# A change to a kernel

A Trainium2 kernel in raw Bass. Each change is traced through the code before it is run; then its result is given, and at the end why.

## The inputs

From the reference program:

~~~python
D_MODEL = 2048
BATCH = 1
SEQ = 256
DEPTH = 2
DEC_BATCH = 8
DEC_SEQ = 8
PAST_LEN = 2048
PAGE_SIZE = 128
N_A_LAYERS = DEPTH // 2
N_B_LAYERS = DEPTH - N_A_LAYERS
HEAD_SIZE_A = 64
N_HEADS_A = D_MODEL // HEAD_SIZE_A
D_DECAY_LORA = max(32, int(round(1.8 * math.sqrt(D_MODEL) / 32)) * 32)
D_AAA_LORA = max(32, int(round(1.8 * math.sqrt(D_MODEL) / 32)) * 32)
HEAD_DIM_B = 128
N_HEADS_B = D_MODEL // HEAD_DIM_B
Q_BLOCK = 128
RMS_EPS = 1e-6
LNX_EPS = 64e-5
kernel_name = "rwkv7_yoco_stickbreaking_step"
_drawn_inputs = setup_inputs
def setup_inputs(seed: int = 0) -> dict:
    key = jax.random.key(seed)
    ks = jax.random.split(key, 32)
    f32 = jnp.float32
    D = D_MODEL
    nrm = lambda i, shape: jax.random.normal(ks[i], shape, f32)
    n_pages = PAST_LEN // PAGE_SIZE
    n_used = DEC_BATCH * n_pages
    n_pool = n_used + max(1, n_used // 4)
    page_table = jax.random.permutation(ks[6], n_pool)[:n_used].reshape(DEC_BATCH, n_pages).astype(jnp.int32)
    return {
        "x_prompt": nrm(0, (BATCH, SEQ, D)),
        "x_sample": nrm(1, (DEC_BATCH, DEC_SEQ, D)),
        "state_shift": nrm(2, (N_A_LAYERS, DEC_BATCH, D)),
        "state_wkv": 0.1 * nrm(3, (N_A_LAYERS, DEC_BATCH, N_HEADS_A, HEAD_SIZE_A, HEAD_SIZE_A)),
        "cache_k": nrm(4, (n_pool, PAGE_SIZE, N_HEADS_B, HEAD_DIM_B)),
        "cache_v": nrm(5, (n_pool, PAGE_SIZE, N_HEADS_B, HEAD_DIM_B)),
        "page_table": page_table,
        "a_norm": 1.0 + 0.02 * nrm(7, (N_A_LAYERS, D)),
        "a_mu": jax.random.uniform(ks[8], (N_A_LAYERS, 6, D), f32),
        "a_w_rkvg": nrm(9, (N_A_LAYERS, 4, D, D)) * D ** -0.5,
        "a_w0": jax.random.uniform(ks[10], (N_A_LAYERS, D), f32, minval=-3.0, maxval=1.0),
        "a_w1": nrm(11, (N_A_LAYERS, D, D_DECAY_LORA)) * D ** -0.5,
        "a_w2": nrm(12, (N_A_LAYERS, D_DECAY_LORA, D)) * 0.1 * D_DECAY_LORA ** -0.5,
        "a_a0": 0.1 * nrm(13, (N_A_LAYERS, D)),
        "a_a1": nrm(14, (N_A_LAYERS, D, D_AAA_LORA)) * D ** -0.5,
        "a_a2": nrm(15, (N_A_LAYERS, D_AAA_LORA, D)) * 0.1 * D_AAA_LORA ** -0.5,
        "a_k_k": 0.85 + 0.05 * nrm(16, (N_A_LAYERS, D)),
        "a_k_a": 1.0 + 0.05 * nrm(17, (N_A_LAYERS, D)),
        "a_r_k": 0.1 * nrm(18, (N_A_LAYERS, N_HEADS_A, HEAD_SIZE_A)),
        "a_lnx_g": 1.0 + 0.02 * nrm(19, (N_A_LAYERS, D)),
        "a_lnx_b": 0.02 * nrm(20, (N_A_LAYERS, D)),
        "a_w_o": nrm(21, (N_A_LAYERS, D, D)) * D ** -0.5,
        "kv_norm": 1.0 + 0.02 * nrm(22, (D,)),
        "w_kv": nrm(23, (D, 2 * D)) * D ** -0.5,
        "b_norm": 1.0 + 0.02 * nrm(24, (N_B_LAYERS, D)),
        "b_w_qg": nrm(25, (N_B_LAYERS, D, 2 * D)) * D ** -0.5,
        "b_logit_bias": jax.random.uniform(ks[28], (N_B_LAYERS, N_HEADS_B), f32, minval=-10.0, maxval=-4.0),
        "b_w_o": nrm(26, (N_B_LAYERS, D, D)) * D ** -0.5,
        "final_norm": 1.0 + 0.02 * nrm(27, (D,)),
    }
def setup_inputs(seed=0):
    import zlib
    import numpy as np
    out = dict(_drawn_inputs(seed))
    spreads = {}
    factors = {'a_w1': 5.793,
     'a_w2': 5.987,
     'a_k_k': 3.556,
     'a_lnx_g': 6.903,
     'a_lnx_b': 6.741,
     'kv_norm': 2.827,
     'b_norm': 8.0,
     'final_norm': 2.828}
    for name, (base, spread) in spreads.items():
        noise = np.random.default_rng([zlib.crc32(name.encode()), seed]).standard_normal(out[name].shape)
        drawn = base * np.exp(spread * noise) if base else spread * noise
        out[name] = __import__('jax').numpy.asarray(drawn.astype(out[name].dtype))
    for name, factor in factors.items():
        out[name] = (out[name] * factor).astype(out[name].dtype)
    return out
~~~

## The kernel

This version passes the check below. Parts that the changes do not touch are left out, as marked.

~~~python
import math
from contextlib import ExitStack
import concourse.bass as bass
from concourse import mybir
F32 = mybir.dt.float32
F32R = mybir.dt.float32r
I32 = mybir.dt.int32
ALU = mybir.AluOpType
ACT = mybir.ActivationFunctionType
P = 128
D = 2048
NM = D // P
SEQ, NB, TS = 256, 8, 8
TOK = SEQ + NB * TS
LORA = 96
# ... lines 16 to 22 left out
VECS = ["a_norm", "kv_norm", "b_norm", "final_norm", "mu0", "mu1", "mu2", "mu3", "mu4", "mu5",
        "w0", "a0", "k_k", "k_a", "r_k", "lnx_g", "lnx_b"]
VEC = {n: i for i, n in enumerate(VECS)}
# ... lines 26 to 36 left out
def weight_buffers(nc, ctx, c_):
    def sb(name, shape):
        return ctx.enter_context(nc.sbuf_tensor(c_.name(name), shape, F32))
    c_.wraw = sb("wraw", [P, 4, QC, GW])
    c_.stage = sb("stage", [P, 4, TOK])
    c_.sig = sb("sig", [P, 4, TOK])
    c_.xtmp = sb("xtmp", [P, 2, 4, TOK])
    c_.xsq = c_.xtmp[:, 0]
    c_.rs = sb("rs", [P, TOK])
def x_buffers(nc, ctx, c_):
    c_.xhi = ctx.enter_context(nc.sbuf_tensor(c_.name("xhi"), [P, NM, TOK], F32R))
    c_.xlo = ctx.enter_context(nc.sbuf_tensor(c_.name("xlo"), [P, NM, TOK], F32R))
# ... lines 49 to 56 left out
def store_group(c_, sp, n, grp, g_all, spilled):
    sp.wait_ge(c_.evacuated, 4 * g_all + 4 + LEAD)
    dst = c_.spill[SP_I[PROJ[n]]].rearrange("m p t -> p m t")[:, bass.ds(4 * grp, 4), :]
    sp.dma_start(dst, c_.stage[:]).then_inc(c_.stored, 16)
# ... lines 61 to 101 left out
def act_split(c_, act, g_all, q):
# ... lines 103 to 111 left out
    act.activation(c_.whi[:, q % 2], c_.wraw[:, q], ACT.Copy).then_inc(c_.whi_ready, 1)
def dve_split(c_, dve, g_all, q):
    dve.wait_ge(c_.whi_ready, 4 * g_all + q + 1)
    dve.tensor_tensor(c_.wlo[:, q % 2], c_.wraw[:, q], c_.whi[:, q % 2],
                      ALU.subtract).then_inc(c_.wlo_ready, 1)
def act_gate(c_, act, n, g_all):
    if n is None or PROJ[n] not in GATED:
        return
    for m in range(4):
        act.wait_ge(c_.bank_full, 4 * g_all + m + 1)
        act.wait_ge(c_.evacuated, 4 * g_all + m - 3 + LEAD)
        act.activation(c_.sig[:, m], c_.psP[:, m, 0:TOK], ACT.Sigmoid).then_inc(c_.sig_ready, 1)
def dve_evacuate(c_, dve, n, g_all, grp):
# ... lines 125 to 127 left out
    for m in range(4):
# ... lines 129 to 137 left out
        if name in GATED:
            before = 16 * sum(PROJ[i] in GATED for i in range(n))
            dve.wait_ge(c_.sig_ready, before + 4 * grp + m + 1)
            dve.tensor_tensor(c_.stage[:, m], ps, c_.sig[:, m], ALU.mult).then_inc(c_.evacuated, 1)
        else:
            dve.tensor_copy(c_.stage[:, m], ps).then_inc(c_.evacuated, 1)
def act_x_quarter(c_, act, j, q):
    act.wait_ge(c_.xtmp_ready, 4 * (j + 1))
    act.activation(c_.xhi[:, 4 * q:4 * q + 4], c_.xtmp[:, j % 2], ACT.Copy).then_inc(c_.xhi_ready, 1)
# ... lines 147 to 151 left out
def dve_x_low(c_, dve, j, q):
    dve.wait_ge(c_.xhi_ready, j + 1)
    dve.tensor_tensor(c_.xlo[:, 4 * q:4 * q + 4], c_.xtmp[:, j % 2], c_.xhi[:, 4 * q:4 * q + 4],
                      ALU.subtract).then_inc(c_.x_ready, 1)
def dve_x_quarter(c_, dve, j, q, source):
    dve_x_tmp(c_, dve, j, q, source)
    dve_x_low(c_, dve, j, q)
def act_projection(c_, act, n, prev, roll=None, rolled=None, first=None):
# ... lines 160 to 174 left out
    group(g0, prev, g0 - 1, before_1=last_quarter if rolled is not None else None,
          first=first)
    with act.Fori(1, 3) as grp:
        group(grp + g0, n, grp + g0 - 1)
    def roll_quarter(q):
        wait_chunk_used(c_, act, g0 + 3, q)
        act_x_quarter(c_, act, roll + q, q)
    group(g0 + 3, n, g0 + 2, after=roll_quarter if roll is not None else None)
def dve_projection(c_, dve, n, prev, roll=None, rolled=None, source=None, source_now=None, first=None):
    g0 = 4 * n
    for q in range(4):
        if first is not None:
            dve_x_quarter(c_, dve, first + q, q, source_now)
        dve_split(c_, dve, g0, q)
        if q == 0:
            dve_evacuate(c_, dve, prev, g0 - 1, 3)
            if rolled is not None:
                dve_x_quarter(c_, dve, rolled + 3, 3, source_now)
# ... lines 193 to 197 left out
    for q in range(4):
        dve_split(c_, dve, g0 + 3, q)
        if q == 0:
            dve_evacuate(c_, dve, n, g0 + 2, 2)
        if roll is not None and q >= 1:
# ... lines 203 to 209 stand in the diff
    for m in range(NM):
        pe.wait_ge(c_.sq_ready, NM * j + m + 1)
        pe.matmul(c_.psN[:, 0:TOK], c_.ones[:], c_.xsq[:, m % 2], start=(m == 0),
                  stop=(m == NM - 1)).then_inc(c_.sq_summed, 1)
def norm_rsqrt_act(c_, act, j):
# ... lines 215 to 221 stand in the diff
        v = VEC[gain] * NM + m
        return dve.scalar_tensor_tensor(out=out, in0=c_.resT[:, m], scalar=c_.vec[:, v:v + 1],
                                        in1=c_.rs[:], op0=ALU.mult, op1=ALU.mult)
    return source
def mixed(c_, p):
    def source(dve, out, m):
        v = VEC[f"mu{p}"] * NM + m
        return dve.scalar_tensor_tensor(out=out, in0=c_.delta[:, m], scalar=c_.vec[:, v:v + 1],
                                        in1=c_.hT[:, m], op0=ALU.mult, op1=ALU.add)
    return source
def opening(nc, c_, a):
    with ExitStack() as ctx:
        def sb(name, shape, dt=F32):
# ... lines 235 to 290 stand in the diff
                               base=0, pattern=[[-1, P]], channel_multiplier=1).then_inc(ident_made, 1)
        @block.vector
        def _(dve):
            dve.memset(c_.ones[:], 1.0).then_inc(const_made, 1)
# ... lines 295 to 391 stand in the diff
                    k = NM * j + m
                    last = pe.matmul(psL[0:LORA, j, 0:TOK], w1[:, j, m], c_.xtmp[:, (k // 4) % 2, k % 4],
                                     start=(m == 0), stop=(m == NM - 1))
                    last.then_inc(mix_used, 1)
            for j in range(2):
                pe.wait_ge(low_ready, j + 1)
                for m in range(NM):
# ... lines 399 to 405 stand in the diff
    c_.wlo = ctx.enter_context(nc.sbuf_tensor(c_.name("wlo"), [P, 2, QC, GW], F32R))
    c_.psP = ctx.enter_context(nc.psum_tensor(c_.name("psP"), [P, 4, 512], F32))
def mixing_projections(nc, c_, a):
    with ExitStack() as ctx:
# ... lines 410 to 412 left out
        def _(pool):
            make_masks(c_, pool)
        @block.sync
        def _(sp):
# ... lines 417 to 421 left out
        def _(pe):
            for n in range(4):
                pe_projection(c_, pe, n, 4 * n)
        @block.scalar
# ... lines 426 to 432 stand in the diff
            dve.sem_inc(c_.evacuated, LEAD)
            dve.sem_inc(c_.stored, 1)
# ... lines 435 to 441 stand in the diff
        self.sem, self.names, self.n, self.seen = sem, {x: i for i, x in enumerate(names)}, len(names), 0
    def wait(self, eng, name, it):
# ... lines 444 to 448 left out
HS = 64
# ... lines 450 to 454 left out
v.Bz t.abT v.D v.F t.akT v.AK t.Dt a.Dt g.ID g.BpP g.BpS t.Vn a.Vn t.D2 a.D2 t.rbT v.RB t.D2t
# ... lines 456 to 471 left out
    while any(place is not None for place, _ in ahead):
# ... lines 473 to 486 left out
class Lane:
    def __init__(self, nc, ctx, k):
        self.k = k
        def sb(name, shape):
            return ctx.enter_context(nc.sbuf_tensor(f"rw{k}_{name}", shape, F32))
        def sem(name):
            return ctx.enter_context(nc.semaphore(f"rw{k}_{name}"))
        self.ins = {x: sb("in_" + x, [P, TOK]) for x in ("r", "k", "v", "s", "a", "g")}
        T = self.T = {x: sb(x, [P, TOK]) for x in
                      ("cs", "csm", "Pc", "Pi", "Pm", "kk0", "sq", "rn", "kk", "Az", "Bz", "Kz", "Rz",
                       "k2", "rk", "Bp", "Kp", "D", "F", "Dt", "AK", "RB", "RK", "Vn", "Bn", "Kn",
                       "D2", "D2t", "D4t", "W1", "Y", "Yt", "Et")}
# ... lines 499 to 516 left out
def mask_buffers(nc, ctx, c_):
    def sb(name, shape):
        return ctx.enter_context(nc.sbuf_tensor("rw_" + name, shape, F32))
    c_.masks = ctx.enter_context(nc.semaphore("rw_masks"))
    c_.blk, c_.blkm, c_.I2 = sb("blk", [P, P]), sb("blkm", [P, P]), sb("I2", [P, HS])
    c_.mS, c_.mI, c_.mD, c_.mF, c_.keep = (sb(x, [P, TOK]) for x in ("mS", "mI", "mD", "mF", "keep"))
    c_.mB, c_.mJ = sb("mB", [P, NB, HS]), sb("mJ", [P, NB])
# ... lines 524 to 574 left out
    c_.n_masks = n[0]
# ... lines 576 to 583 left out
def recurrence(nc, c_, a):
    with ExitStack() as ctx:
        def sem(name):
            return ctx.enter_context(nc.semaphore("rw_" + name))
# ... lines 588 to 603 left out
        def _(sp):
# ... lines 605 to 607 left out
            def load_early(l, i, prior):
# ... lines 609 to 619 left out
                src = a["state_wkv"][0].rearrange("b (m h) v k -> m (h v) b k", h=2)
# ... lines 621 to 652 left out
        def _(pool):
            pool.wait_ge(masks, c_.n_masks)
            def prepare(l, i):
# ... lines 656 to 666 left out
                v.wait(pool, "D", i)
# ... lines 668 to 690 left out
            def run(l, i):
                mj = mJ[:].unsqueeze(2).to_broadcast([P, NB, HS])
                for name, out, src in (("Bx", l.Bx, "Bn"), ("Kx", l.Kx, "Kn")):
                    yield AT["g." + name]
                    l.a.wait(pool, src, i)
# ... lines 696 to 699 left out
        def _(act):
# ... lines 701 to 760 left out
        def _(dve):
# ... lines 762 to 887 left out
        def _(pe):
# ... lines 889 to 965 left out
            def run(l, i):
                T, ST, SA = l.T, l.ST, l.SA
                for name in [x[2:] for x in RUN if x[0] == "t"]:
# ... lines 969 to 998 left out
                    else:
# ... lines 1000 to 1006 left out
                        elif step == "SA":
                            need(l.v, f"U{c}", i)
                            heads(l, name, i, [(at(T["X"], c), l.U[:], 0, HS)])
                        elif step == "S":
                            need(l.v, f"SA{c}", i)
                            heads(l, name, i, [(at(T["Bn"], c), new[:], 0, HS),
                                               (at(T["Kn"], c), at(T["Vn"], c), 0, HS)])
# ... lines 1014 to 1017 left out
def middle(nc, c_, a):
    with ExitStack() as ctx:
        split_buffers(nc, ctx, c_)
        c_.psN = ctx.enter_context(nc.psum_tensor(c_.name("psN"), [P, 512], F32))
# ... lines 1022 to 1025 left out
        def _(sp):
            load_group(c_, sp, wo, 0, None)
            for n in (wo, kk, kv, q, g2):
                sp_projection(c_, sp, n, n + 1 if n < g2 else None, first_store=(n == wo))
                if n == kk:
                    sp.dma_start(c_.res_spill.rearrange("m p t -> p m t"), c_.resT[:]).then_inc(res_stored, 16)
            store_group(c_, sp, g2, 3, 4 * g2 + 3, None)
            sp.wait_ge(res_stored, 16)
            sp.wait_ge(c_.stored, 16 * 32 + 1)
# ... lines 1035 to 1041 stand in the diff
            pe_projection(c_, pe, g2, 20)
        @block.scalar
# ... lines 1044 to 1051 stand in the diff
            act_projection(c_, act, q, kv, rolled=20)
            act_projection(c_, act, g2, q)
            act_gate(c_, act, g2, 4 * g2 + 3)
        @block.vector
        def _(dve):
            dve_projection(c_, dve, wo, None)
            dve_evacuate(c_, dve, wo, 4 * wo + 3, 3)
            dve.wait_ge(c_.rs_ready, 2)
            dve_projection(c_, dve, kk, None, source_now=normed(c_, "kv_norm"), first=16)
            dve_projection(c_, dve, kv, kk, roll=20, source=normed(c_, "b_norm"))
            dve_projection(c_, dve, q, kv, rolled=20, source_now=normed(c_, "b_norm"))
# ... lines 1063 to 1066 left out
ZW = P + SEQ
# ... lines 1068 to 1070 left out
def prompt_attention(nc, c_, a):
    with ExitStack() as ctx:
        def sb(name, shape, dt=F32):
            return ctx.enter_context(nc.sbuf_tensor("pa_" + name, shape, dt))
        def sem(name):
            return ctx.enter_context(nc.semaphore("pa_" + name))
# ... lines 1077 to 1094 left out
        def _(sp):
            sp.dma_start(bcol[:], a["b_logit_bias"][0].rearrange("(h o) -> h o", o=1)).then_inc(b_in, 16)
# ... lines 1097 to 1106 left out
            def store(i):
                for x, buf, mark in (("k", kn, "kn"), ("v", vn, "vn")):
                    s.wait(sp, mark, i)
                    sp.sem_inc(passed, 1)
                    for tt in range(2):
                        dst = a[f"o_{x}_p"][0, tt * P:(tt + 1) * P]
                        sp.dma_start(dst[:, bass.ds(HG * i, HG), :], buf[:, :, tt]).then_inc(kv_stored, 16)
                    dst = a[f"o_{x}_s"].rearrange("b t h d -> (b t) h d")
                    sp.dma_start(dst[:, bass.ds(HG * i, HG), :], buf[0:NB * TS, :, 2]).then_inc(kv_stored, 16)
# ... lines 1116 to 1123 left out
        def _(pool):
# ... lines 1125 to 1149 left out
        def _(act):
# ... lines 1151 to 1174 left out
        def _(dve):
            dve.wait_ge(b_in, 16)
            dve.tensor_scalar(bdiag[:], c_.ident[0:NHB, 0:NHB], bcol[:, 0:1], None, ALU.mult).then_inc(bias_made, 1)
# ... lines 1178 to 1207 left out
        def _(pe):
# ... lines 1209 to 1213 left out
            def rows(name, src, i):
# ... lines 1215 to 1220 left out
            with pe.Fori(0, NHB // HG) as i:
# ... lines 1222 to 1238 left out
                for h in range(HG):
                    pe.matmul(psB[:, h, 0:P], vn[:, h, 0], attT[:, h, 0:P], start=True, stop=True)
                    pe.matmul(psB[:, h, P:SEQ], vn[:, h, 0], attT[:, h, P:2 * P], start=True, stop=False)
                    last = pe.matmul(psB[:, h, P:SEQ], vn[:, h, 1], attT[:, h, 2 * P:ZW], start=False, stop=True)
                t.done(last, "o")
def closing(nc, c_, a):
    with ExitStack() as ctx:
        weight_buffers(nc, ctx, c_)
        split_buffers(nc, ctx, c_)
        yn = ctx.enter_context(nc.sbuf_tensor("yn", [P, 3, D], F32))
        c_.psN = ctx.enter_context(nc.psum_tensor(c_.name("psN"), [P, 512], F32))
        psT = ctx.enter_context(nc.psum_tensor("out_ps", [P, 3, 512], F32))
# ... lines 1251 to 1256 left out
        def _(sp):
            load_group(c_, sp, bo, 0, None)
            sp.wait_ge(c_.x_ready, 28)
            sp.dma_start(c_.resT[:], c_.res_spill.rearrange("m p t -> p m t")).then_inc(res_in, 16)
            sp_projection(c_, sp, bo, None, first_store=True)
            sp.wait_ge(out_ready, NM)
            for tt in range(2):
                sp.dma_start(a["o_y_p"][0, tt * P:(tt + 1) * P], yn[:, tt]).then_inc(y_stored, 16)
            sp.dma_start(a["o_y_s"].rearrange("b t d -> (b t) d"), yn[0:NB * TS, 2]).then_inc(y_stored, 16)
            sp.wait_ge(y_stored, 48)
# ... lines 1267 to 1273 stand in the diff
                    pe.wait_ge(out_ready, m - 2)
                for tt in range(3):
                    n = P if tt < 2 else NB * TS
                    last = pe.transpose(psT[0:n, m % 3, tt * P:(tt + 1) * P], c_.yT[:, m, tt * P:tt * P + n],
                                        c_.ident[:])
                last.then_inc(turned, 1)
        @block.scalar
        def _(act):
            for q in range(4):
# ... lines 1283 to 1290 stand in the diff
                               psT[:, m % 3, 0:2 * P].rearrange("p (t c) -> p t c", t=2), ACT.Copy)
                act.activation(yn[0:64, 2, m * P:(m + 1) * P], psT[0:64, m % 3, 2 * P:3 * P],
                               ACT.Copy).then_inc(out_ready, 1)
        @block.vector
        def _(dve):
            for q in range(4):
                dve.wait_ge(c_.xhi_ready, 24 + q + 1)
                dve.tensor_tensor(c_.xlo[:, 4 * q:4 * q + 4], c_.yT[:, 4 * q:4 * q + 4],
                                  c_.xhi[:, 4 * q:4 * q + 4], ALU.subtract).then_inc(c_.x_ready, 1)
# ... lines 1300 to 1302 left out
            dve.wait_ge(c_.rs_ready, 3)
            src = normed(c_, "final_norm")
            for m in range(NM):
                src(dve, c_.yT[:, m], m).then_inc(y_ready, 1)
# ... lines 1307 to 1311 left out
def sample_attention(nc, c_, a):
    with ExitStack() as ctx:
        def sb(name, shape, dt=F32):
            return ctx.enter_context(nc.sbuf_tensor("sa_" + name, shape, dt))
        def sem(name):
            return ctx.enter_context(nc.semaphore("sa_" + name))
# ... lines 1318 to 1331 left out
        psT = ctx.enter_context(nc.psum_tensor("sa_psT", [P, 512], F32))
        psM = ctx.enter_context(nc.psum_tensor("sa_psM", [P, 512], F32))
        ps_new, ps_turn, ps_fin = psM[:, 0:NEW], psM[0:NEW, 64:192], psM[:, 192:320]
        k_in, v_in = [sem(f"k_in{q}") for q in range(2)], [sem(f"v_in{q}") for q in range(2)]
# ... lines 1336 to 1338 left out
        abs_ready, exp_ready, ln_ready, sp_ready = (sem(x) for x in ("abs", "exp", "ln", "sp"))
# ... lines 1340 to 1352 left out
        def _(sp):
            sp.dma_start(pt[:], a["page_table"].rearrange("(o b) n -> o (b n)", o=1)).then_inc(pt_in, 16)
            sp.dma_start(vnew[:], a["o_v_s"].rearrange("b t h d -> (b t) (h d)")).then_inc(vn_in, 16)
# ... lines 1356 to 1358 left out
            def load_keys(k):
                if k >= 2:
                    sp.wait_ge(scored, k - 1)
                for pg in range(KB):
                    src = a["cache_k"][bass.ds(page(k, pg), 1), :, :, :].rearrange("o d h s -> (o d) h s")
                    sp.dma_start(kraw[:, k % 2, pg], src).then_inc(k_in[k % 2], 16)
            def load_values(k):
                if k >= 2:
                    sp.wait_ge(valued, k - 1)
                for pg in range(KB):
                    src = a["cache_v"][bass.ds(page(k, pg), 1), :, :, :].rearrange("o s h d -> (o s) (h d)")
                    sp.dma_start(vraw[:, k % 2, pg], src).then_inc(v_in[k % 2], 16)
# ... lines 1371 to 1376 left out
        def _(pool):
# ... lines 1378 to 1406 left out
        def _(act):
            act.preload_act_table_set("natural_log_exp_and_others")
            def magnitude(u):
                z_, w_, _ = buffers(u)
# ... lines 1411 to 1421 left out
                act.activation(w_, w_, ACT.Exp, scale=-1.0).then_inc(exp_ready, 1)
                act.wait_ge(exp_ready, u + 1)
                act.activation(w_, w_, ACT.Ln, bias=c_.ones[:, 0:1]).then_inc(ln_ready, 1)
            def weights(u):
                z_, w_, _ = buffers(u)
                act.wait_ge(arg_ready, u + 1)
                act.activation(w_, z_, ACT.Exp).then_inc(att_ready, 1)
            def turned(k):
                if k % NBLK == 0:
# ... lines 1431 to 1434 left out
                    act.activation(st_n[:], ps_turn, ACT.Copy).then_inc(stn_ready, 1)
# ... lines 1436 to 1438 left out
                act.activation(st[:, k % 2].rearrange("p t r -> p (t r)"), psT[:], ACT.Copy).then_inc(st_ready, 1)
            def output(b):
# ... lines 1441 to 1443 left out
                act.activation(osb[:, 2:4], psO[:, 2:4], ACT.Copy).then_inc(o_copied, 1)
# ... lines 1445 to 1458 left out
        def _(dve):
# ... lines 1460 to 1474 left out
            def rest(u):
                z_, w_, rc_ = buffers(u)
                n = NEW if u % 5 == 0 else BK
                dve.wait_ge(ln_ready, u + 1)
# ... lines 1479 to 1483 left out
                dve.tensor_tensor_scan(out=rc_[:, n - 1::-1], data0=onesz[:, 0:n], data1=w_[:, n - 1::-1],
                                       initial=0.0 if u % 5 == 0 else buffers(u - 1)[2][:, 0:1],
                                       op0=ALU.mult, op1=ALU.add).then_inc(rc_ready, 1)
                dve.wait_ge(rc_ready, u + 1)
                dve.tensor_tensor(z_, z_, rc_, ALU.subtract).then_inc(arg_ready, 1)
# ... lines 1489 to 1493 left out
            def gated(b):
                dve.wait_ge(final_summed, b + 1)
                dve.tensor_tensor(c_.yT[:, :, SEQ + TS * b:SEQ + TS * b + TS],
                                  ps_fin.rearrange("p (h q) -> p h q", h=NHB),
                                  c_.gS[:, :, TS * b:TS * b + TS], ALU.mult).then_inc(final_out, 1)
# ... lines 1499 to 1513 left out
        def _(pe):
# ... lines 1515 to 1540 left out
            def turn(k):
                u = unit(k)
                if k % NBLK == 0:
                    b = k // NBLK
                    pe.wait_ge(att_ready, u)
                    pe.transpose(ps_turn, w_n[:], c_.ident[:]).then_inc(new_turned, 1)
# ... lines 1547 to 1552 left out
            def values(k):
                b = k // NBLK
                pe.wait_ge(v_in[k % 2], 64 * (k // 2 + 1))
# ... lines 1556 to 1592 left out
def program(nc, a):
    c_ = Core()
    with ExitStack() as ctx:
        def sb(name, shape, dt=F32):
            return ctx.enter_context(nc.sbuf_tensor(name, shape, dt))
        def sem(name):
            return ctx.enter_context(nc.semaphore(name))
        used = set()
        def name(x):
            while x in used:
                x += "_"
            used.add(x)
            return x
        c_.name = name
        c_.W = {"r": a["a_w_rkvg"][0, 0], "k": a["a_w_rkvg"][0, 1], "v": a["a_w_rkvg"][0, 2],
                "g": a["a_w_rkvg"][0, 3], "wo": a["a_w_o"][0], "kk": a["w_kv"][:, 0:D],
                "kv": a["w_kv"][:, D:2 * D], "q": a["b_w_qg"][0][:, 0:D],
                "g2": a["b_w_qg"][0][:, D:2 * D], "bo": a["b_w_o"][0]}
        c_.spill = nc.dram_tensor("spill", [len(SPILL), NM, P, TOK], F32, kind="Internal").ap()
        c_.res_spill = nc.dram_tensor("res_spill", [NM, P, TOK], F32, kind="Internal").ap()
# ... lines 1613 to 1619 stand in the diff
        c_.evacuated = sem("evacuated")
        c_.stored = sem("stored")
        c_.bank_full = sem("bank_full")
        c_.chunk_used = sem("chunk_used")
        c_.sig_ready = sem("sig_ready")
        c_.xtmp_ready = sem("xtmp_ready")
        c_.xhi_ready = sem("xhi_ready")
        c_.x_ready = sem("x_ready")
        c_.sq_ready = sem("sq_ready")
        c_.sq_summed = sem("sq_summed")
        c_.ln_ready = sem("ln_ready")
        c_.rs_ready = sem("rs_ready")
        c_.w_in = [sem(f"w_in{q}") for q in range(4)]
        with ExitStack() as cm:
            mask_buffers(nc, cm, c_)
            with ExitStack() as ch:
# ... lines 1636 to 1643 stand in the diff
                recurrence(nc, c_, a)
                weight_buffers(nc, cx, c_)
                middle(nc, c_, a)
        c_.yT = c_.resT
        with ExitStack() as ca:
# ... lines 1649 to 1651 left out
            c_.biasQ = ca.enter_context(nc.sbuf_tensor("biasQ", [P, 1], F32))
            prompt_attention(nc, c_, a)
# ... lines 1654 to 1686 stand in the diff
~~~

## The check

Each version is built for the chip and then run in the instruction-level simulator with its race detector on. The run must end, and the outputs must be finite and agree with the reference within bounds. A version can fail by a data race, a semaphore race, a deadlock, NaN or inf, wrong values, a read of memory that it has not written, or a refusal by the build. The simulator fills memory that was never written with NaN and refuses most reads of bytes that still belong to an earlier tile.

## Change 1, to the kernel above

~~~diff
--- before.py
+++ after.py
@@ -203,7 +203,7 @@
             dve_x_quarter(c_, dve, roll + q - 1, q - 1, source)
 def norm_squares_act(c_, act, j):
     for m in range(NM):
-        if m >= 2:
+        if NM * j + m >= 2:
             act.wait_ge(c_.sq_summed, NM * j + m - 1)
         act.activation(c_.xsq[:, m % 2], c_.resT[:, m], ACT.Square).then_inc(c_.sq_ready, 1)
 def norm_sum_pe(c_, pe, j):
@@ -215,7 +215,7 @@
     act.wait_ge(c_.sq_summed, NM * (j + 1))
     act.activation(c_.rs[:], c_.psN[:, 0:TOK], ACT.Ln, bias=c_.consts[:, 0:1],
                    scale=1.0 / D).then_inc(c_.ln_ready, 1)
-    act.wait_ge(c_.ln_ready, j + 1)
+    act.wait_ge(c_.ln_ready, j + 2)
     act.activation(c_.rs[:], c_.rs[:], ACT.Exp, scale=-0.5).then_inc(c_.rs_ready, 1)
 def normed(c_, gain):
     def source(dve, out, m):
@@ -235,56 +235,53 @@
             return ctx.enter_context(nc.sbuf_tensor(name, shape, dt))
         def sem(name):
             return ctx.enter_context(nc.semaphore(name))
-        xnat = sb("xnat", [P, 3, D])
-        shnat = sb("shnat", [NB, D])
-        vnat = sb("vnat", [P, 3, P])
         shT = sb("shT", [P, NM, NB])
-        lastT = sb("lastT", [P, NB + 1, NM])
-        lastN = sb("lastN", [P, 2, P])
+        lastT = sb("lastT", [P, NM, NB + 1])
         w1 = sb("w1s", [P, 2, NM, LORA])
         w2 = sb("w2s", [LORA, 2, D])
         low = sb("low", [LORA, 2, TOK])
-        psT = ctx.enter_context(nc.psum_tensor("psT", [P, 4, 512], F32))
-        psN = c_.psN = ctx.enter_context(nc.psum_tensor(c_.name("psN"), [P, 512], F32))
+        psU = ctx.enter_context(nc.psum_tensor("psU", [P, 4, 512], F32))
+        psN = ctx.enter_context(nc.psum_tensor(c_.name("psN"), [P, 512], F32))
         psL = ctx.enter_context(nc.psum_tensor("psL", [P, 2, 512], F32))
-        psV = ctx.enter_context(nc.psum_tensor("psV", [P, 512], F32))
-        x_in, v_in, sh_in, lora_in = sem("x_in"), sem("v_in"), sem("sh_in"), sem("lora_in")
+        x_in, vec_in, sh_in, lora_in = [sem(f"x_in{q}") for q in range(4)], sem("vec_in"), sem("sh_in"), sem("lora_in")
         ident_made, const_made = sem("ident_made"), sem("const_made")
-        vec_turned, x_turned, sh_turned = sem("vec_turned"), sem("x_turned"), sem("sh_turned")
-        x_out, vec_ready, sh_ready = sem("x_out"), sem("vec_ready"), sem("sh_ready")
-        h_ready, delta_ready = sem("h_ready"), sem("delta_ready")
+        squared, sq_total, gained = sem("squared"), sem("sq_total"), sem("gained")
+        h_ready, delta_p, delta_s, delta_0 = sem("h_ready"), sem("delta_p"), sem("delta_s"), sem("delta_0")
         low_ready, up_summed, up_out = sem("low_ready"), sem("up_summed"), sem("up_out")
-        last_ready, last_turned, last_out, last_stored = (sem("last_ready"), sem("last_turned"),
-                                                          sem("last_out"), sem("last_stored"))
-        mix_ready, mix_used, up_stored = sem("mix_ready"), sem("mix_used"), sem("up_stored")
+        last_ready, last_stored = sem("last_ready"), sem("last_stored")
+        mix_ready, mix_used = sem("mix_ready"), sem("mix_used")
+        up_stored = [sem("up_stored_0"), sem("up_stored_1")]
+        h, dl = c_.hT, c_.delta
+        xsq = [c_.sig, c_.stage]
         block = ctx.enter_context(nc.Block())
+        def quarter(x, q):
+            return x[:, 4 * q:4 * q + 4]
         @block.sync
         def _(sp):
-            for n, name in enumerate(VECS):
-                src = a[name].rearrange("(m p) -> m p", p=P)
-                sp.dma_start(vnat[16 * (n % 8):16 * (n % 8) + 16, n // 8], src).then_inc(v_in, 16)
-            for t in range(2):
-                sp.dma_start(xnat[:, t], a["x_prompt"][0, t * P:(t + 1) * P]).then_inc(x_in, 16)
-            sp.dma_start(xnat[0:64, 2], a["x_sample"].rearrange("b t d -> (b t) d")).then_inc(x_in, 16)
-            sp.dma_start(shnat[:], a["state_shift"][0]).then_inc(sh_in, 16)
-            for j, (d1, d2) in enumerate((("a_w1", "a_w2"), ("a_a1", "a_a2"))):
-                sp.dma_start(w1[:, j], a[d1][0].rearrange("(m p) n -> p m n", p=P)).then_inc(lora_in, 16)
-                sp.dma_start(w2[:, j], a[d2][0]).then_inc(lora_in, 16)
+            for q in range(4):
+                sp.dma_start(quarter(c_.resT, q), a["xT"][:, 4 * q:4 * q + 4]).then_inc(x_in[q], 16)
+            sp.dma_start(c_.vec[:], a["vecs"]).then_inc(vec_in, 16)
+            sp.dma_start(shT[:], a["shT"]).then_inc(sh_in, 16)
+            sp.dma_start(w1[:], a["lora_w1"]).then_inc(lora_in, 16)
+            sp.dma_start(w2[:], a["lora_w2"]).then_inc(lora_in, 16)
             load_group(c_, sp, 0, 0, None)
-            sp.wait_ge(last_out, 2)
-            sp.dma_start(a["o_shift_s"][0].rearrange("b (m p) -> (b m) p", p=P),
-                         lastN[:, 0]).then_inc(last_stored, 16)
-            sp.dma_start(a["o_shift_p"][0, 0].rearrange("(m p) -> m p", p=P),
-                         lastN[0:NM, 1]).then_inc(last_stored, 16)
+            sp.wait_ge(last_ready, 2)
+            sp.dma_start(a["o_shift"], lastT[:]).then_inc(last_stored, 16)
             for j, name in enumerate(("s", "a")):
                 for g in range(4):
                     sp.wait_ge(up_out, 16 * j + 4 * g + 4)
+                    buf = (c_.stage, c_.sig)[g % 2]
                     sp.dma_start(c_.spill[SP_I[name]].rearrange("m p t -> p m t")[:, 4 * g:4 * g + 4],
-                                 c_.stage[:]).then_inc(up_stored, 16)
-            sp.wait_ge(up_stored, 16 * 8)
-            sp.wait_ge(last_stored, 32)
+                                 buf[:]).then_inc(up_stored[g % 2], 16)
+            for g in range(2):
+                sp.wait_ge(up_stored[g], 16 * 4)
+            sp.wait_ge(last_stored, 16)
         @block.gpsimd
         def _(pool):
+            for q in range(4):
+                pool.wait_ge(h_ready, q + 1)
+                pool.tensor_tensor(quarter(dl, q)[:, :, 1:SEQ], quarter(h, q)[:, :, 0:SEQ - 1],
+                                   quarter(h, q)[:, :, 1:SEQ], ALU.subtract).then_inc(delta_p, 1)
             pool.memset(c_.ident[:], 0.0).then_inc(ident_made, 1)
             pool.wait_ge(ident_made, 1)
             pool.affine_select(out=c_.ident[:], in_=c_.ident[:], compare_op=ALU.not_equal, fill=1.0,
@@ -295,97 +292,88 @@
             dve.memset(c_.consts[:, 0:1], RMS_EPS).then_inc(const_made, 1)
             dve.memset(c_.consts[:, 1:2], LNX_EPS).then_inc(const_made, 1)
             dve.memset(c_.consts[:, 2:3], 10.0 * math.log(2.0)).then_inc(const_made, 1)
-            dve.wait_ge(vec_turned, 3)
-            dve.tensor_copy(c_.vec[:, 0:NM * len(VECS)], psV[:, 0:NM * len(VECS)]).then_inc(vec_ready, 1)
-            dve.wait_ge(sh_turned, 1)
-            dve.tensor_copy(shT[:], psV[:, 384:512].rearrange("p (m b) -> p m b", m=NM)).then_inc(sh_ready, 1)
-            dve.wait_ge(vec_ready, 1)
             dve.wait_ge(c_.rs_ready, 1)
-            src = normed(c_, "a_norm")
-            for m in range(NM):
-                src(dve, c_.hT[:, m], m).then_inc(h_ready, 1)
-            dve.wait_ge(h_ready, NM)
-            dve.wait_ge(sh_ready, 1)
-            h, dl = c_.hT, c_.delta
-            dve.tensor_tensor(dl[:, :, 1:SEQ], h[:, :, 0:SEQ - 1], h[:, :, 1:SEQ],
-                              ALU.subtract).then_inc(delta_ready, 1)
-            dve.tensor_scalar(dl[:, :, 0:1], h[:, :, 0:1], -1.0, None, ALU.mult).then_inc(delta_ready, 1)
-            for b in range(NB):
-                t0 = SEQ + b * TS
-                dve.tensor_tensor(dl[:, :, t0 + 1:t0 + TS], h[:, :, t0:t0 + TS - 1],
-                                  h[:, :, t0 + 1:t0 + TS], ALU.subtract).then_inc(delta_ready, 1)
-                dve.tensor_tensor(dl[:, :, t0:t0 + 1], shT[:, :, b:b + 1], h[:, :, t0:t0 + 1],
-                                  ALU.subtract).then_inc(delta_ready, 1)
-                dve.tensor_copy(lastT[:, b], h[:, :, t0 + TS - 1]).then_inc(last_ready, 1)
-            dve.tensor_copy(lastT[:, NB], h[:, :, SEQ - 1]).then_inc(last_ready, 1)
-            dve.wait_ge(last_turned, 1)
-            dve.tensor_copy(lastN[:, 0], psN[:, 384:512]).then_inc(last_out, 1)
-            dve.wait_ge(last_turned, 2)
-            dve.tensor_copy(lastN[0:NM, 1], psN[0:NM, 384:512]).then_inc(last_out, 1)
-            dve.wait_ge(delta_ready, 2 + 2 * NB)
+            for q in range(4):
+                dve.wait_ge(gained, 4 * q + 4)
+                dve.tensor_tensor(quarter(h, q), quarter(h, q), c_.rs[:].unsqueeze(1).to_broadcast([P, 4, TOK]),
+                                  ALU.mult).then_inc(h_ready, 1)
+            def tokens(x, q):
+                return quarter(x, q)[:, :, SEQ:TOK].rearrange("p m (b u) -> p m b u", u=TS)
+            dve.wait_ge(sh_in, 16)
+            for q in range(4):
+                dve.wait_ge(h_ready, q + 1)
+                for i in range(4 * q, 4 * q + 4):
+                    ht = h[:, i, SEQ:TOK].rearrange("p (b u) -> p b u", u=TS)
+                    dt = dl[:, i, SEQ:TOK].rearrange("p (b u) -> p b u", u=TS)
+                    dve.tensor_tensor(dt[:, :, 1:TS], ht[:, :, 0:TS - 1], ht[:, :, 1:TS],
+                                      ALU.subtract).then_inc(delta_s, 1)
+                dve.tensor_tensor(tokens(dl, q)[:, :, :, 0], quarter(shT, q), tokens(h, q)[:, :, :, 0],
+                                  ALU.subtract).then_inc(delta_s, 1)
+            dve.wait_ge(delta_0, 1)
             for j in range(2):
                 source = mixed(c_, 4 + j)
                 for m in range(NM):
                     k = NM * j + m
                     if k >= 8:
                         dve.wait_ge(mix_used, k - 7)
+                    if j == 0 and m % 4 == 0:
+                        dve.wait_ge(delta_p, m // 4 + 1)
+                        dve.wait_ge(delta_s, 5 * (m // 4) + 5)
                     source(dve, c_.xtmp[:, (k // 4) % 2, k % 4], m).then_inc(mix_ready, 1)
+            for q in range(4):
+                if q < 2:
+                    dve.wait_ge(mix_used, 28 + 4 * q)
+                dve_x_quarter(c_, dve, q, q, mixed(c_, 0))
         @block.scalar
         def _(act):
             act.preload_act_table_set("natural_log_exp_and_others")
+            for q in range(4):
+                act.wait_ge(x_in[q], 16)
+                if q >= 2:
+                    act.wait_ge(sq_total, 4 * q - 4)
+                act.activation(xsq[q % 2][:], quarter(c_.resT, q), ACT.Square).then_inc(squared, 1)
+            act.wait_ge(vec_in, 16)
             for m in range(NM):
-                act.wait_ge(x_turned, m + 1)
-                act.activation(c_.resT[:, m], psT[:, m % 4, 0:TOK], ACT.Copy).then_inc(x_out, 1)
-            act.wait_ge(x_out, NM)
-            norm_squares_act(c_, act, 0)
-            act.wait_ge(const_made, 4)
-            norm_rsqrt_act(c_, act, 0)
+                if m == 8:
+                    act.wait_ge(const_made, 4)
+                    act.wait_ge(sq_total, NM)
+                    act.activation(c_.rs[:], psN[:, 0:TOK], ACT.Ln, bias=c_.consts[:, 0:1],
+                                   scale=1.0 / D).then_inc(c_.ln_ready, 1)
+                    act.wait_ge(c_.ln_ready, 1)
+                    act.activation(c_.rs[:], c_.rs[:], ACT.Exp, scale=-0.5).then_inc(c_.rs_ready, 1)
+                v = VEC["a_norm"] * NM + m
+                act.activation(h[:, m], c_.resT[:, m], ACT.Copy, scale=c_.vec[:, v:v + 1]).then_inc(gained, 1)
+            act.wait_ge(h_ready, 4)
+            act.activation(dl[:, :, 0:1], h[:, :, 0:1], ACT.Copy, scale=-1.0).then_inc(delta_0, 1)
+            act.activation(lastT[:, :, NB:NB + 1], h[:, :, SEQ - 1:SEQ], ACT.Copy).then_inc(last_ready, 1)
+            act.activation(lastT[:, :, 0:NB], h[:, :, SEQ + TS - 1:TOK:TS], ACT.Copy).then_inc(last_ready, 1)
             act.preload_act_table(ACT.Sigmoid)
             for j in range(2):
                 act.wait_ge(mix_used, NM * (j + 1))
                 act.activation(low[:, j], psL[0:LORA, j, 0:TOK],
                                ACT.Tanh if j == 0 else ACT.Copy).then_inc(low_ready, 1)
-            act.wait_ge(vec_ready, 1)
             for j in range(2):
                 for m in range(NM):
                     k = NM * j + m
                     act.wait_ge(up_summed, k + 1)
-                    if k >= 4 and k % 4 == 0:
-                        act.wait_ge(up_stored, 16 * (k // 4))
+                    if k >= 8 and k % 4 == 0:
+                        act.wait_ge(up_stored[(k // 4) % 2], 16 * (k // 8))
                     v = VEC[("w0", "a0")[j]] * NM + m
-                    act.activation(c_.stage[:, m % 4], psT[:, m % 4, 0:TOK], ACT.Sigmoid,
+                    buf = (c_.stage, c_.sig)[(k // 4) % 2]
+                    act.activation(buf[:, m % 4], psU[:, m % 4, 0:TOK], ACT.Sigmoid,
                                    bias=c_.vec[:, v:v + 1]).then_inc(up_out, 1)
+                    if k in (7, 11, 15, 19):
+                        q = k // 4 - 1
+                        act_x_quarter(c_, act, q, q)
         @block.tensor
         def _(pe):
-            pe.wait_ge(ident_made, 2)
-            pe.wait_ge(v_in, 16 * len(VECS))
             pe.wait_ge(const_made, 4)
-            for t in range(3):
-                w = min(P, NM * len(VECS) - P * t)
-                pe.transpose(psV[:, P * t:P * t + w], vnat[0:w, t], c_.ident[0:w, 0:w]).then_inc(vec_turned, 1)
-            pe.wait_ge(sh_in, 16)
-            pe.wait_ge(vec_ready, 1)
             for m in range(NM):
-                last = pe.transpose(psV[:, 384 + NB * m:384 + NB * m + NB], shnat[:, m * P:(m + 1) * P],
-                                    c_.ident[0:NB, 0:NB])
-            last.then_inc(sh_turned, 1)
-            pe.wait_ge(x_in, 48)
-            for m in range(NM):
-                if m >= 4:
-                    pe.wait_ge(x_out, m - 3)
-                for t in range(3):
-                    w = (P, P, NB * TS)[t]
-                    last = pe.transpose(psT[:, m % 4, t * P:t * P + w], xnat[0:w, t, m * P:(m + 1) * P],
-                                        c_.ident[0:w, 0:w])
-                last.then_inc(x_turned, 1)
-            norm_sum_pe(c_, pe, 0)
-            pe.wait_ge(last_ready, NB + 1)
-            pe.wait_ge(c_.rs_ready, 1)
-            pe.transpose(psN[:, 384:512], lastT[:, 0:NB].rearrange("p b m -> p (b m)"),
-                         c_.ident[:]).then_inc(last_turned, 1)
-            pe.wait_ge(last_out, 1)
-            pe.transpose(psN[0:NM, 384:512], lastT[:, NB], c_.ident[:]).then_inc(last_turned, 1)
-            pe.wait_ge(lora_in, 64)
+                if m % 4 == 0:
+                    pe.wait_ge(squared, m // 4 + 1)
+                pe.matmul(psN[:, 0:TOK], c_.ones[:], xsq[(m // 4) % 2][:, m % 4], start=(m == 0),
+                          stop=(m == NM - 1)).then_inc(sq_total, 1)
+            pe.wait_ge(lora_in, 32)
             for j in range(2):
                 for m in range(NM):
                     pe.wait_ge(mix_ready, NM * j + m + 1)
@@ -399,7 +387,7 @@
                     k = NM * j + m
                     if k >= 4:
                         pe.wait_ge(up_out, k - 3)
-                    pe.matmul(psT[:, m % 4, 0:TOK], w2[:, j, m * P:(m + 1) * P], low[:, j],
+                    pe.matmul(psU[:, m % 4, 0:TOK], w2[:, j, m * P:(m + 1) * P], low[:, j],
                               start=True, stop=True).then_inc(up_summed, 1)
 def split_buffers(nc, ctx, c_):
     c_.whi = ctx.enter_context(nc.sbuf_tensor(c_.name("whi"), [P, 2, QC, GW], F32R))
@@ -426,7 +414,7 @@
         def _(act):
             for n in range(4):
                 act_projection(c_, act, n, n - 1 if n else None, roll=4 * n + 4 if n < 3 else None,
-                               rolled=4 * n if n else None, first=None if n else 0)
+                               rolled=4 * n if n else None)
             act_gate(c_, act, 3, 15)
         @block.vector
         def _(dve):
@@ -435,7 +423,7 @@
             for n in range(4):
                 dve_projection(c_, dve, n, n - 1 if n else None, roll=4 * n + 4 if n < 3 else None,
                                rolled=4 * n if n else None, source=mixed(c_, n + 1) if n < 3 else None,
-                               source_now=mixed(c_, n), first=None if n else 0)
+                               source_now=mixed(c_, n))
             dve_evacuate(c_, dve, 3, 15, 3)
 class Marks:
     def __init__(self, sem, names):
@@ -1035,7 +1023,7 @@
         @block.tensor
         def _(pe):
             pe_projection(c_, pe, wo, 12)
-            norm_sum_pe(c_, pe, 1)
+            norm_sum_pe(c_, pe, 0)
             pe_projection(c_, pe, kk, 16)
             pe_projection(c_, pe, kv, 16)
             pe_projection(c_, pe, q, 20)
@@ -1044,8 +1032,8 @@
         def _(act):
             act_projection(c_, act, wo, None)
             act.wait_ge(c_.evacuated, 4 * (4 * wo + 4) + LEAD)
-            norm_squares_act(c_, act, 1)
-            norm_rsqrt_act(c_, act, 1)
+            norm_squares_act(c_, act, 0)
+            norm_rsqrt_act(c_, act, 0)
             act.preload_act_table(ACT.Sigmoid)
             act_projection(c_, act, kk, None, first=16)
             act_projection(c_, act, kv, kk, roll=20)
@@ -1267,7 +1255,7 @@
         @block.tensor
         def _(pe):
             pe_projection(c_, pe, bo, 24)
-            norm_sum_pe(c_, pe, 2)
+            norm_sum_pe(c_, pe, 1)
             for m in range(NM):
                 pe.wait_ge(y_ready, m + 1)
                 if m >= 3:
@@ -1283,8 +1271,8 @@
                 act.activation(c_.xhi[:, 4 * q:4 * q + 4], c_.yT[:, 4 * q:4 * q + 4], ACT.Copy).then_inc(c_.xhi_ready, 1)
             act_projection(c_, act, bo, None)
             act.wait_ge(c_.evacuated, 4 * (4 * bo + 4) + LEAD)
-            norm_squares_act(c_, act, 2)
-            norm_rsqrt_act(c_, act, 2)
+            norm_squares_act(c_, act, 1)
+            norm_rsqrt_act(c_, act, 1)
             for m in range(NM):
                 act.wait_ge(turned, m + 1)
                 act.activation(yn[:, 0:2, m * P:(m + 1) * P],
@@ -1613,7 +1601,7 @@
         c_.ident = sb("ident", [P, P])
         c_.ones = sb("ones", [P, P])
         c_.consts = sb("consts", [P, 4])
-        c_.vec = sb("vec", [P, 3 * P])
+        c_.vec = sb("vec", [P, NM * len(VECS)])
         c_.resT = sb("resT", [P, NM, TOK])
         c_.wlo_ready = sem("wlo_ready")
         c_.whi_ready = sem("whi_ready")
@@ -1636,8 +1624,8 @@
                 weight_buffers(nc, ch, c_)
                 c_.hT = ch.enter_context(nc.sbuf_tensor("hT", [P, NM, TOK], F32))
                 c_.delta = ch.enter_context(nc.sbuf_tensor("delta", [P, NM, TOK], F32))
+                x_buffers(nc, ch, c_)
                 opening(nc, c_, a)
-                x_buffers(nc, ch, c_)
                 mixing_projections(nc, c_, a)
             with ExitStack() as cx:
                 x_buffers(nc, cx, c_)
@@ -1654,33 +1642,53 @@
             sample_attention(nc, c_, a)
         x_buffers(nc, ctx, c_)
         closing(nc, c_, a)
-OUTS = (("o_y_p", (1, SEQ, D)), ("o_y_s", (NB, TS, D)), ("o_shift_p", (1, 1, D)),
+OUTS = (("o_y_p", (1, SEQ, D)), ("o_y_s", (NB, TS, D)), ("o_shift", (P, NM, NB + 1)),
         ("o_wkv_p", (1, 1, D // HS, HS, HS)), ("o_k_p", (1, SEQ, NHB, DH)), ("o_v_p", (1, SEQ, NHB, DH)),
-        ("o_shift_s", (1, NB, D)), ("o_wkv_s", (1, NB, D // HS, HS, HS)),
+        ("o_wkv_s", (1, NB, D // HS, HS, HS)),
         ("o_k_s", (NB, TS, NHB, DH)), ("o_v_s", (NB, TS, NHB, DH)))
-def vector_views(a):
-    for i in range(6):
-        a[f"mu{i}"] = a["a_mu"][0, i]
+def channel_vectors(inputs):
+    rows = {f"mu{i}": inputs["a_mu"][0, i] for i in range(6)}
     for x in ("w0", "a0", "k_k", "k_a", "lnx_g", "lnx_b"):
-        a[x] = a["a_" + x][0]
+        rows[x] = inputs["a_" + x][0]
     for x in ("a_norm", "b_norm"):
-        a[x] = a[x][0]
-    a["r_k"] = a["a_r_k"][0].rearrange("h n -> (h n)")
+        rows[x] = inputs[x][0]
+    for x in ("kv_norm", "final_norm"):
+        rows[x] = inputs[x]
+    rows["r_k"] = inputs["a_r_k"][0].reshape(D)
+    return [rows[x].reshape(NM, P) for x in VECS]
+def channels_first(rows):
+    import numpy as np
+    return np.transpose(rows.reshape(len(rows), NM, P), (2, 1, 0))
+def laid_out(inputs):
+    import numpy as np
+    inputs = {name: np.asarray(value) for name, value in inputs.items()}
+    tokens = np.concatenate([inputs["x_prompt"][0], inputs["x_sample"].reshape(NB * TS, D)])
+    out = {
+        "xT": channels_first(tokens),
+        "shT": channels_first(inputs["state_shift"][0]),
+        "vecs": np.concatenate(channel_vectors(inputs)).T,
+        "lora_w1": np.stack([inputs[x][0].reshape(NM, P, LORA).transpose(1, 0, 2) for x in ("a_w1", "a_a1")], axis=1),
+        "lora_w2": np.stack([inputs[x][0] for x in ("a_w2", "a_a2")], axis=1),
+        "cache_k": np.transpose(inputs["cache_k"], (0, 3, 2, 1)),
+    }
+    for x in ("state_wkv", "cache_v", "page_table", "a_w_rkvg", "a_w_o", "w_kv", "b_w_qg", "b_logit_bias", "b_w_o"):
+        out[x] = inputs[x]
+    return out
 def kernel(**inputs):
     import numpy as np
     import concourse.bacc as bacc
     from concourse.bass_utils import run_bass_kernel_spmd
     nc = bacc.Bacc("TRN2", target_bir_lowering=False, num_devices=1)
     a, arrays = {}, {}
-    for name, value in inputs.items():
-        if name == "cache_k":
-            value = np.transpose(value, (0, 3, 2, 1))
+    for name, value in laid_out(inputs).items():
         arrays["in_" + name] = np.ascontiguousarray(value)
         a[name] = nc.dram_tensor("in_" + name, arrays["in_" + name].shape,
                                  mybir.dt.from_np(arrays["in_" + name].dtype), kind="ExternalInput").ap()
     for name, shape in OUTS:
         a[name] = nc.dram_tensor(name, shape, F32, kind="ExternalOutput").ap()
-    vector_views(a)
     program(nc, a)
     r = run_bass_kernel_spmd(nc, [arrays], core_ids=[0])
-    return tuple(r.results[0][name] for name, _ in OUTS)
+    o = {name: r.results[0][name] for name, _ in OUTS}
+    shift = np.transpose(o["o_shift"], (2, 1, 0)).reshape(NB + 1, D)
+    return (o["o_y_p"], o["o_y_s"], np.ascontiguousarray(shift[NB:].reshape(1, 1, D)), o["o_wkv_p"], o["o_k_p"],
+            o["o_v_p"], np.ascontiguousarray(shift[:NB].reshape(1, NB, D)), o["o_wkv_s"], o["o_k_s"], o["o_v_s"])
~~~

### Trace

**Step 1. The diff, in order.**
- `norm_squares_act`: guard becomes `NM * j + m >= 2`. `norm_rsqrt_act`: `ln_ready` target becomes `j + 2`.
- `opening` buffers: `xnat`, `shnat`, `vnat`, `lastN`, `psV` go. `lastT` becomes `[P, NM, NB+1]`, `psT` becomes `psU`, `psN` is local. New semaphores: `x_in[4]`, `vec_in`, `squared`, `sq_total`, `gained`, `delta_p/s/0`, `up_stored[2]`.
- sync: loads `xT`, `vecs`, `shT` and LoRA weights directly, stores `o_shift`, alternates `stage`/`sig`.
- gpsimd: prompt deltas. vector: rs multiply, sample deltas, x quarters 0-3. scalar: squares, gain copies, column-0 delta, `lastT`, x-high quarters. tensor: transposes removed, sum of squares into `psN`.
- mixing: `first=0` dropped. middle/closing: norm indices 0 and 1.
- program: `vec` is 272 wide, `x_buffers` comes before `opening`. Host: layouts and outputs.

**Step 2. Norm counters.** Does anything still count the opening in `sq_ready`/`sq_summed`? The opening now uses `squared` and `sq_total`. Middle (j=0) counts 1..16. Closing (j=1) counts 17..32; at m=0 it waits `sq_summed` 15, at m=2 it waits 17, which is the m=0 matmul of that pass. `ln_ready` is raised once in opening, so middle waits 2 and closing 3. `dve.wait_ge(c_.rs_ready, 2)` and `3` match the three Exps.

**Step 3. Space.** Opening in bytes per partition, taking QC=4, GW=512 (those constants are left out): persistent 512+512+16+1088+20480=22608; masks 512+512+256+6400+2048+32=9760; weight buffers 32768+5120+5120+10240+1280=54528; hT and delta 40960; xhi and xlo 40960; own 512+576+12288+16384+2560=32320. The total is 201136, against about 212992 usable. Mixing holds the same outer buffers plus `whi`/`wlo` at 32768, more than 32320, and it already fitted with a larger `vec`. PSUM: 4+1+2 = 7 banks.

**Step 4. Squares.** ACT writes q=0 to `sig`, q=1 to `stage`; q=2 waits `sq_total` 4, the four readers of `sig`; q=3 waits 8, the readers of `stage`. PE waits `squared` 1, 2, 3, 4 at m=0, 4, 8, 12. `ones` is covered by `const_made` 4, which has four memsets. One group with `start=(m == 0)` fills one bank, and ACT reads `psN` after `sq_total` 16. Could `m == 8` block ACT? PE needs only `squared` 4, already issued. No cycle.

**Step 5. h.** ACT writes `h[:, m]` with `scale=c_.vec[:, v:v + 1]` after `vec_in` 16. A `[128,1]` pointer scale is an operand ACTIVATE takes; the page on ScalarE allows scale and bias as pointers. Whether the builder restricts it for Copy is not printed. DVE multiplies quarter q in place after `rs_ready` 1 and `gained` 4q+4; ACT is then writing only later m. The rs Exp waits `ln_ready` 1, so its in-place read is ordered.

**Step 6. Delta.** Pool writes columns 1..255 after `h_ready` q+1. DVE writes 256..319: five increments per quarter, 20 in all, matching `5 * (m // 4) + 5` = 5, 10, 15, 20. ACT writes column 0 after `h_ready` 4, and DVE waits `delta_0` 1. Ranges are disjoint and cover 0..319. Shapes: `tokens(dl,q)[:, :, :, 0]` is [P,4,8], as is `quarter(shT,q)`; `ht[:, :, 0:7]` is [P,8,7]. Do Pool's added ident predecessors matter? Pool touches only SBUF, and memset to affine_select keeps its wait.

**Step 7. Removed waits.** PE's `ident_made` 2 is gone with its transposes, so no opening instruction outside Pool reads `ident`. Its next readers are in later blocks. Is the last affine_select complete by then? The end of `nc.Block()` stands between; the left-out lines do not show an explicit wait, and the select has the whole LoRA phase to finish. This ordering remains the least visible. DVE reads of `vec` follow ACT's `vec_in` through `gained`.

**Step 8. LoRA mix and xtmp.** k=8 reuses slot (0,0) after `mix_used` 1; k=31 waits 24. X quarter 0 overwrites `xtmp[:, 0]`, last held by k=24..27: waits 28. Quarter 1 overwrites k=28..31: waits 32. Quarter 2 follows `xhi_ready` 1, taken in `dve_x_low` for q=0; any further wait is in left-out `dve_x_tmp`, called with the same j as formerly.

**Step 9. Deadlock between x quarters and the up projection?** ACT passes `mix_used` 32 first, then at k=7 waits `xtmp_ready` 4. DVE supplies that needing only `mix_used` 28. DVE quarter 0 then waits `xhi_ready` 1 before going on, which ACT gave at k=7; k=11, 15, 19 repeat it. PE's `up_out` k-3 and SP's stores depend on no later ACT instruction.

**Step 10. Stores.** Stage: k=8 waits `up_stored[0]` 16, k=16 waits 32, k=24 waits 48. Sig: k=12, 20, 28 wait 16, 32, 48. Each buffer's next store is issued only after ACT has passed the previous wait, so no two in-flight DMAs fill one count. Finals are 64 each, four stores each. k=4 writes `sig`, whose square readers ended by `sq_total` 16. `psU` reuse keeps `up_out` k-3.

**Step 11. lastT.** `263:320:8` gives 8 columns; two ACT writes, `last_ready` 2, one store, waited at 16. Host transpose gives [9,16,128], channel m·128+p; row 8 is the prompt. The return order matches the old OUTS.

**Step 12. Mixing.** Quarters j=0..3 now bring `xtmp_ready` to 16, `xhi_ready` and `x_ready` to 4 before mixing; roll starts at j=4, so closing's 24+q+1 and 28 still hold. `xhi`/`xlo` live in `ch` across both blocks, with the data intact.

**Step 13. Host layouts.** `xT` [128,16,320], `shT` [128,16,8], `vecs` [128,272] in VECS order, `lora_w1` [128,2,16,96], `lora_w2` [96,2,2048]: each equals its tile. All names in `c_.W` stay in `laid_out`.

**Step 14. Weighing.** No printed line gives a fault. The riskiest new access is the overwrite of `xtmp` by x quarters 0 and 1, closed by `dve.wait_ge(mix_used, 28 + 4 * q)`. Left open are the pointer scale on Copy in the builder and `ident` across the block end; neither shows a failure. The forecast is that the version passes.

Verdict before the run: it passes the check (chance of passing: 86 in 100).

### Result

The version passed the check. It also gave the right result on a Trainium2 chip.

## Why change 1 passed

A near version failed with a semaphore race:

~~~text
SemaphoreRace: Activation (I-296) waits for semaphore $142 up_stored >= 16, which can be met by SP (I-67) (incremented it to 16) and also by SP (I-69) (incremented it to 32): on hardware the wait may pass after either.
~~~

From that version to this one:

~~~diff
--- before.py
+++ after.py
@@ -250,5 +250,6 @@
         low_ready, up_summed, up_out = sem("low_ready"), sem("up_summed"), sem("up_out")
         last_ready, last_stored = sem("last_ready"), sem("last_stored")
-        mix_ready, mix_used, up_stored = sem("mix_ready"), sem("mix_used"), sem("up_stored")
+        mix_ready, mix_used = sem("mix_ready"), sem("mix_used")
+        up_stored = [sem("up_stored_0"), sem("up_stored_1")]
         h, dl = c_.hT, c_.delta
         xsq = [c_.sig, c_.stage]
@@ -272,6 +273,7 @@
                     buf = (c_.stage, c_.sig)[g % 2]
                     sp.dma_start(c_.spill[SP_I[name]].rearrange("m p t -> p m t")[:, 4 * g:4 * g + 4],
-                                 buf[:]).then_inc(up_stored, 16)
-            sp.wait_ge(up_stored, 16 * 8)
+                                 buf[:]).then_inc(up_stored[g % 2], 16)
+            for g in range(2):
+                sp.wait_ge(up_stored[g], 16 * 4)
             sp.wait_ge(last_stored, 16)
         @block.gpsimd
@@ -356,5 +358,5 @@
                     act.wait_ge(up_summed, k + 1)
                     if k >= 8 and k % 4 == 0:
-                        act.wait_ge(up_stored, 16 * (k // 4 - 1))
+                        act.wait_ge(up_stored[(k // 4) % 2], 16 * (k // 8))
                     v = VEC[("w0", "a0")[j]] * NM + m
                     buf = (c_.stage, c_.sig)[(k // 4) % 2]
~~~

The likeliest place to break was the store of `c_.stage` and `c_.sig` to the spill while ACT refills them. At k=8 ACT has issued groups 0 and 1, so both stores can be in flight. In the near version both raised one `up_stored`, and ACT waited `16 * (k // 4 - 1)` = 16. The message names that wait: I-67 brings the count to 16 and I-69 to 32, and either can meet it. ACT could then overwrite `stage` while its store is still reading it.

Here the store uses `.then_inc(up_stored[g % 2], 16)` and the wait is `act.wait_ge(up_stored[(k // 4) % 2], 16 * (k // 8))`. For `stage`, k=8, 16, 24 wait 16, 32, 48; for `sig`, k=12, 20, 28 wait the same. A buffer's next store needs four more `up_out`, which ACT gives only after the wait, so one semaphore never counts two stores in flight. `sp.wait_ge(up_stored[g], 16 * 4)` covers four stores each.

The message decides the race. The Trainium skill's DMA page gives the same rule: the 16 engines finish independently, so a wait that counts only one of two stores in flight needs a semaphore that the other does not raise.

The trace in hindsight. The forecast was right. Step 10 decided it, with the correct counts and the reason that no two stores in flight fill one count. Step 14 names the `xtmp` overwrite as riskiest, although the near failure lies in step 10's lines. Step 3 rests on assumed values of `QC` and `GW`, step 8 in part on the left-out `dve_x_tmp`. Step 7 argues from how long `affine_select` has to finish, which is no ordering. The passes in the simulator and on the chip settle that the builder takes the pointer scale on Copy, and that the run showed no fault from `ident`.

To carry over. When a staging buffer drained by DMA becomes two that alternate, give each buffer its own completion semaphore, then recount each refill wait as the number of earlier stores from that buffer times 16.
